# A change to a kernel

A Trainium2 kernel in Tile. Each change is traced through the code before it is run; then its result is given, and at the end why.

## The inputs

From the reference program:

~~~python
D_MODEL = 1024
BATCH = 1
SEQ = 2048
DEPTH = 1
CHUNK = 64
N_MIXERS = 3
PLE_DIM = 256
D_FF = 4 * D_MODEL
NORM_EPS = 1e-6
SSM_GROUP = 16
SSM_GROUPS = D_MODEL // SSM_GROUP
SSM_STATE = 64
DT_MIN = 1e-3
DT_MAX = 1e-1
CONV_WIDTH = 3
FOX_HEAD_DIM = 64
FOX_HEADS = D_MODEL // FOX_HEAD_DIM
Q_BLOCK = 128
N_SSM_LAYERS = len(range(0, DEPTH, N_MIXERS))
N_CONV_LAYERS = len(range(1, DEPTH, N_MIXERS))
N_FOX_LAYERS = len(range(2, DEPTH, N_MIXERS))
kernel_name = "interleaved_s5_shortconv_fox_trunk"
_drawn_inputs = setup_inputs
def setup_inputs(seed: int = 0) -> dict:
    key = jax.random.key(seed)
    ks = jax.random.split(key, 26)
    f32 = jnp.float32
    nrm = lambda k, shape, s: jax.random.normal(k, shape, f32) * s
    gain = lambda k, shape: 1.0 + 0.05 * jax.random.normal(k, shape, f32)
    ns, nc, nf = N_SSM_LAYERS, N_CONV_LAYERS, N_FOX_LAYERS
    G, P, H = SSM_GROUPS, SSM_STATE, SSM_GROUP
    lam_im_init = jnp.broadcast_to(jnp.arange(P, dtype=f32) * math.pi, (ns, G, P))
    return {
        "x": nrm(ks[0], (BATCH, SEQ, D_MODEL), 1.0),
        "p": nrm(ks[1], (DEPTH, BATCH, SEQ, PLE_DIM), 1.0),
        "norm_mix": gain(ks[2], (DEPTH, D_MODEL)),
        "norm_ffn": gain(ks[3], (DEPTH, D_MODEL)),
        "norm_ple": gain(ks[4], (DEPTH, D_MODEL)),
        "norm_final": gain(ks[5], (D_MODEL,)),
        "ssm_lam_re": -0.5 + 0.01 * jax.random.normal(ks[6], (ns, G, P), f32),
        "ssm_lam_im": lam_im_init + 0.01 * jax.random.normal(ks[7], (ns, G, P), f32),
        "ssm_log_dt": jax.random.uniform(ks[8], (ns, G), f32, math.log(DT_MIN), math.log(DT_MAX)),
        "ssm_b_re": nrm(ks[9], (ns, G, P, H), (2 * H) ** -0.5),
        "ssm_b_im": nrm(ks[10], (ns, G, P, H), (2 * H) ** -0.5),
        "ssm_c_re": nrm(ks[11], (ns, G, H, P), (2 * P) ** -0.5),
        "ssm_c_im": nrm(ks[12], (ns, G, H, P), (2 * P) ** -0.5),
        "ssm_d": nrm(ks[13], (ns, D_MODEL), 1.0),
        "ssm_w_glu": nrm(ks[14], (ns, D_MODEL, 2 * D_MODEL), D_MODEL ** -0.5),
        "conv_w_in": nrm(ks[15], (nc, D_MODEL, 3 * D_MODEL), D_MODEL ** -0.5),
        "conv_w": nrm(ks[16], (nc, CONV_WIDTH, D_MODEL), CONV_WIDTH ** -0.5),
        "conv_w_out": nrm(ks[17], (nc, D_MODEL, D_MODEL), D_MODEL ** -0.5),
        "fox_w_in": nrm(ks[18], (nf, D_MODEL, 3 * D_MODEL + FOX_HEADS), D_MODEL ** -0.5),
        "fox_b_f": 3.0 + 0.5 * jax.random.normal(ks[19], (nf, FOX_HEADS), f32),
        "fox_w_out": nrm(ks[20], (nf, D_MODEL, D_MODEL), D_MODEL ** -0.5),
        "mlp_w1": nrm(ks[21], (DEPTH, D_MODEL, D_FF), D_MODEL ** -0.5),
        "mlp_w2": nrm(ks[22], (DEPTH, D_FF, D_MODEL), D_FF ** -0.5),
        "ple_w": nrm(ks[23], (DEPTH, PLE_DIM, D_MODEL), PLE_DIM ** -0.5),
        "ple_gate_w": nrm(ks[24], (DEPTH, D_MODEL, D_MODEL), D_MODEL ** -0.5),
    }
def setup_inputs(seed=0):
    import zlib
    import numpy as np
    out = dict(_drawn_inputs(seed))
    spreads = {}
    factors = {'norm_mix': 2.73,
     'norm_ple': 26.102,
     'ssm_lam_re': 64.0,
     'ssm_log_dt': 2.669,
     'ssm_b_re': 10.042,
     'ssm_b_im': 9.838,
     'ssm_c_re': 3.74,
     'ssm_c_im': 10.011}
    for name, (base, spread) in spreads.items():
        noise = np.random.default_rng([zlib.crc32(name.encode()), seed]).standard_normal(out[name].shape)
        drawn = base * np.exp(spread * noise) if base else spread * noise
        out[name] = __import__('jax').numpy.asarray(drawn.astype(out[name].dtype))
    for name, factor in factors.items():
        out[name] = (out[name] * factor).astype(out[name].dtype)
    return out
~~~

## The kernel

This version passes the check below.

~~~python
import math
from contextlib import ExitStack
import concourse.bass as bass
import concourse.tile as tile
from concourse import mybir
from concourse.masks import make_identity
from concourse._compat import with_exitstack
F32 = mybir.dt.float32
F32R = mybir.dt.float32r
I32 = mybir.dt.int32
AF = mybir.ActivationFunctionType
ALU = mybir.AluOpType
PSUM = bass.MemoryType.PSUM
DRAM = bass.MemoryType.DRAM
P = 128
L = 2048
D = 1024
G = 64
H = 16
S = 64
T = 8
C = 128
HALF = T * C
KT = D // P
DFF = 4 * D
PLE = 256
EPS = 1e-6
NOCT = 8
MAGIC = 12582912.0
MANUAL = {mybir.EngineType.PE, mybir.EngineType.DVE, mybir.EngineType.Activation}
@with_exitstack
def trunk(
    ctx: ExitStack,
    tc: tile.TileContext,
    x: bass.AP,
    p: bass.AP,
    norm_mix: bass.AP,
    norm_ffn: bass.AP,
    norm_ple: bass.AP,
    norm_final: bass.AP,
    lam_re: bass.AP,
    lam_im: bass.AP,
    log_dt: bass.AP,
    b_re: bass.AP,
    b_im: bass.AP,
    c_re: bass.AP,
    c_im: bass.AP,
    d_skip: bass.AP,
    w_glu: bass.AP,
    w1: bass.AP,
    w2: bass.AP,
    ple_w: bass.AP,
    gate_w: bass.AP,
    out: bass.AP,
    dbg=None,
):
    nc = tc.nc
    pe, dve, act, pool, sp = nc.tensor, nc.vector, nc.scalar, nc.gpsimd, nc.sync
    def dump(name, ap):
        if dbg and name in dbg:
            sp.dma_start(out=dbg[name], in_=ap)
    xv = x[0].rearrange("(b c t) d -> b c t d", b=2, t=T)
    ov = out[0].rearrange("(b c t) d -> b c t d", b=2, t=T)
    pv = p[0, 0].rearrange("(b c t) d -> b c t d", b=2, t=T)
    def tt(o, a, b, op):
        return dve.tensor_tensor(out=o, in0=a, in1=b, op=op)
    def mul(o, a, b):
        return tt(o, a, b, ALU.mult)
    def add(o, a, b):
        return tt(o, a, b, ALU.add)
    def sub(o, a, b):
        return tt(o, a, b, ALU.subtract)
    def ts(o, a, s1, op0, s2=None, op1=None):
        if s2 is None:
            return dve.tensor_scalar(out=o, in0=a, scalar1=s1, scalar2=None, op0=op0)
        return dve.tensor_scalar(out=o, in0=a, scalar1=s1, scalar2=s2, op0=op0, op1=op1)
    def stt(o, a, s, b, op0, op1):
        return dve.scalar_tensor_tensor(out=o, in0=a, scalar=s, in1=b, op0=op0, op1=op1)
    def f32(ap):
        return ap.bitcast(F32)
    const = ctx.enter_context(tc.tile_pool(name="const", bufs=1))
    small = ctx.enter_context(tc.tile_pool(name="small", bufs=2))
    actp = ctx.enter_context(tc.tile_pool(name="actp", bufs=32))
    ps_tp = ctx.enter_context(tc.tile_pool(name="ps_tp", bufs=2, space=PSUM))
    ps_s5 = ctx.enter_context(tc.tile_pool(name="ps_s5", bufs=2, space=PSUM))
    ps_mm = ctx.enter_context(tc.tile_pool(name="ps_mm", bufs=4, space=PSUM))
    dram = ctx.enter_context(tc.tile_pool(name="dram", bufs=1, space=DRAM))
    w_d = dram.tile([NOCT, P, 8 * P], F32, name="w_d")
    v_d = dram.tile([NOCT, P, 8 * P], F32, name="v_d")
    k_d = dram.tile([G, H, 15 * H], F32, name="k_d")
    y_d = dram.tile([KT, 2, P, 512], F32, name="y_d")
    pp_d = dram.tile([2, T, P, D], F32, name="pp_d")
    ident = const.tile([P, P], F32, name="ident")
    make_identity(nc, ident)
    al = const.tile([P, 8, NOCT, 2, 2, 4], F32, name="al")
    carry = const.tile([P, 2, 32], F32, name="carry")
    dve.memset(carry, 0.0)
    g_ffn = const.tile([P, KT], F32, name="g_ffn")
    g_ple = const.tile([P, KT], F32, name="g_ple")
    def rstd_of(ss, n, name):
        v = small.tile([P, T], F32, tag="rs_v", name=f"v_{name}")[:, :n]
        ts(v, ss, 1.0 / D, ALU.mult, EPS, ALU.add)
        h = small.tile([P, T], I32, tag="rs_h", name=f"h_{name}")[:, :n]
        ts(h, v.bitcast(I32), 1, ALU.logical_shift_right)
        hf = small.tile([P, T], F32, tag="rs_f", name=f"hf_{name}")[:, :n]
        dve.tensor_copy(out=hf, in_=h)
        yi = small.tile([P, T], I32, tag="rs_i", name=f"yi_{name}")[:, :n]
        ts(yi, hf, -1.0, ALU.mult, 1597463007.0, ALU.add)
        y = yi.bitcast(F32)
        for k in range(3):
            q = small.tile([P, T], F32, tag="rs_q", name=f"q{k}_{name}")[:, :n]
            mul(q, y, y)
            stt(q, q, -0.5, v, ALU.mult, ALU.mult)
            y2 = small.tile([P, T], F32, tag=f"rs_y{k}", name=f"y{k}_{name}", bufs=4 if k == 2 else 2)[:, :n]
            stt(y2, q, 1.5, y, ALU.add, ALU.mult)
            y = y2
        return y
    def stat_loads(hb):
        tiles = []
        for t in range(T):
            for k in range(2):
                tl = actp.tile([P, 512], F32, tag="act", name=f"xld_{hb}_{t}_{k}")
                sp.dma_start(out=tl, in_=xv[hb, :, t, k * 512:(k + 1) * 512])
                tiles.append((t, k, tl))
        return tiles
    def stat_squares(hb, tiles):
        ss = small.tile([P, 2, T], F32, tag="ss", name=f"ss_{hb}")
        for t, k, tl in tiles:
            act.activation(tl, tl, AF.Square, accum_out=ss[:, k, t:t + 1])
        return ss
    def stat_rstd(hb, ss):
        s1 = small.tile([P, T], F32, tag="s1", name=f"s1_{hb}")
        add(s1, ss[:, 0], ss[:, 1])
        return rstd_of(s1[:, :], T, f"x{hb}")
    s5 = ExitStack()
    par = s5.enter_context(tc.tile_pool(name="par", bufs=1, side="right"))
    tmp = ExitStack()
    pr0 = tmp.enter_context(tc.tile_pool(name="pr0", bufs=1, side="right"))
    lamn = pr0.tile([G, 2, 2, S], F32, name="lamn")
    for d in range(2):
        sp.dma_start(out=lamn[:, 0, d], in_=lam_re[0])
        sp.dma_start(out=lamn[:, 1, d], in_=lam_im[0])
    ldt = pr0.tile([P, G], F32, name="ldt")
    sp.dma_start(out=ldt, in_=log_dt[0].partition_broadcast(P))
    bn = [pr0.tile([G, 2 * S, H], F32, name=f"bn{i}") for i in range(2)]
    cn = [pr0.tile([G, H, 2 * S], F32, name=f"cn{i}") for i in range(2)]
    for i, b in enumerate((b_re, b_im)):
        sp.dma_start(out=bn[i][:, 0:S], in_=b[0])
        pool.tensor_copy(out=bn[i][:, S:], in_=bn[i][:, 0:S])
    xs0 = stat_loads(0)
    for i, c in enumerate((c_re, c_im)):
        sp.dma_start(out=cn[i][:, :, 0:S], in_=c[0])
        pool.tensor_copy(out=cn[i][:, :, S:], in_=cn[i][:, :, 0:S])
    gmix = pr0.tile([P, D], F32, name="gmix")
    sp.dma_start(out=gmix, in_=norm_mix[0].partition_broadcast(P))
    dn = pr0.tile([H, 2, 4, 32], F32, name="dn")
    pool.memset(dn, 0.0)
    sp.dma_start(out=dn[:, 0, :, 0:H], in_=d_skip[0].rearrange("(j q h) -> j q h", q=4, h=H))
    sp.dma_start(out=dn[:, 1, :, 0:H], in_=norm_mix[0].rearrange("(j q h) -> j q h", q=4, h=H))
    gn = pr0.tile([KT, 2, P], F32, name="gn")
    sp.dma_start(out=gn[:, 0], in_=norm_ffn[0].rearrange("(k q) -> k q", q=P))
    sp.dma_start(out=gn[:, 1], in_=norm_ple[0].rearrange("(k q) -> k q", q=P))
    zpad = pr0.tile([P, KT, 7 * H], F32, name="zpad")
    pool.memset(zpad, 0.0)
    sp.dma_start(
        out=k_d[:].rearrange("(a b) h r -> (b h) a r", b=8)[:, :, 0:7 * H], in_=zpad)
    def ptile(name, shape=(P, G), dt=F32):
        return pr0.tile(list(shape), dt, name=name)
    tpl = ps_tp.tile([P, 2, G], F32, tag="tp", name="tp_lam")
    for i in range(2):
        pe.transpose(out=tpl[:, i], in_=lamn[:, i].rearrange("g d s -> g (d s)"),
                     identity=ident[0:G, 0:G])
    lam = ptile("lam", (P, 2, G))
    act.copy(lam, tpl)
    lr, li = lam[:, 0], lam[:, 1]
    tps = ps_tp.tile([P, 64], F32, tag="tp", name="tp_small")
    pe.transpose(out=tps[:, 0:16], in_=dn[:, 0].rearrange("j q h -> j (q h)"), identity=ident[0:H, 0:H])
    pe.transpose(out=tps[:, 16:32], in_=dn[:, 1].rearrange("j q h -> j (q h)"), identity=ident[0:H, 0:H])
    pe.transpose(out=tps[:, 32:40], in_=gn[:, 0], identity=ident[0:KT, 0:KT])
    pe.transpose(out=tps[:, 40:48], in_=gn[:, 1], identity=ident[0:KT, 0:KT])
    act.copy(g_ffn, tps[:, 32:40])
    act.copy(g_ple, tps[:, 40:48])
    dm = ptile("dm", (P, 2, H))
    act.copy(dm, tps[:, 0:32].rearrange("p (a b) -> p a b", a=2))
    dl = ptile("dl", (P, H))
    mul(dl, dm[:, 0], dm[:, 1])
    mask16 = ptile("mask16", (P, H))
    add(mask16, ident[:, 0:16], ident[:, 32:48])
    add(mask16, mask16, ident[:, 64:80])
    add(mask16, mask16, ident[:, 96:112])
    dg = par.tile([P, H, H], F32, name="dg")
    mul(dg, dl[:].unsqueeze(2).broadcast_to([P, H, H]), mask16[:].unsqueeze(1).broadcast_to([P, H, H]))
    LOG2E = 1.4426950408889634
    LN2_HI = 0.693145751953125
    LN2_LO = 1.4286067653301404e-06
    def exp_of(o, a, name):
        xc = ptile(f"xc_{name}")
        ts(xc, a, -87.0, ALU.max, 88.5, ALU.min)
        t = ptile(f"t_{name}")
        ts(t, xc, LOG2E, ALU.mult, MAGIC + 127.0, ALU.add)
        n = ptile(f"n_{name}")
        ts(n, t, MAGIC + 127.0, ALU.subtract)
        r = ptile(f"r_{name}")
        stt(r, n, -LN2_HI, xc, ALU.mult, ALU.add)
        stt(r, n, -LN2_LO, r, ALU.mult, ALU.add)
        q = ptile(f"q_{name}")
        ts(q, r, 1.0 / 5040, ALU.mult)
        for k in range(6, 0, -1):
            stt(q, q, 1.0 / math.factorial(k), r, ALU.add, ALU.mult)
        e = ptile(f"e_{name}", dt=I32)
        ts(e, t[:].bitcast(I32), 0x1FF, ALU.bitwise_and, 23, ALU.logical_shift_left)
        stt(o, q, 1.0, e[:].bitcast(F32), ALU.add, ALU.mult)
    dt = ptile("dt")
    exp_of(dt, ldt, "dt")
    th = ptile("th")
    mul(th, li, dt)
    la = ptile("la")
    mul(la, lr, dt)
    mag = ptile("mag")
    exp_of(mag, la, "mag")
    t_sc = ptile("t_sc")
    ts(t_sc, th, 2.0 / math.pi, ALU.mult, MAGIC, ALU.add)
    n_sc = ptile("n_sc")
    ts(n_sc, t_sc, MAGIC, ALU.subtract)
    r_sc = ptile("r_sc")
    stt(r_sc, n_sc, -1.5703125, th, ALU.mult, ALU.add)
    stt(r_sc, n_sc, -4.837512969970703e-4, r_sc, ALU.mult, ALU.add)
    stt(r_sc, n_sc, -7.549789948768648e-8, r_sc, ALU.mult, ALU.add)
    z_sc = ptile("z_sc")
    mul(z_sc, r_sc, r_sc)
    sn = ptile("sn")
    ts(sn, z_sc, -1.9515295891e-4, ALU.mult, 8.3321608736e-3, ALU.add)
    mul(sn, sn, z_sc)
    stt(sn, sn, -1.6666654611e-1, z_sc, ALU.add, ALU.mult)
    mul(sn, sn, r_sc)
    add(sn, sn, r_sc)
    cs = ptile("cs")
    ts(cs, z_sc, 2.443315711809948e-5, ALU.mult, -1.388731625493765e-3, ALU.add)
    mul(cs, cs, z_sc)
    stt(cs, cs, 4.166664568298827e-2, z_sc, ALU.add, ALU.mult)
    stt(cs, cs, -0.5, z_sc, ALU.add, ALU.mult)
    ts(cs, cs, 1.0, ALU.add)
    qi = ptile("qi", dt=I32)
    fo = ptile("fo")
    go = ptile("go")
    ts(qi, t_sc[:].bitcast(I32), 1, ALU.bitwise_and)
    dve.tensor_copy(out=fo, in_=qi)
    ts(go, fo, -1.0, ALU.mult, 1.0, ALU.add)
    t_c1 = ptile("t_c1")
    ts(t_c1, t_sc, 1.0, ALU.add)
    sg = []
    for i, src in enumerate((t_sc, t_c1)):
        si = ptile(f"si{i}", dt=I32)
        ts(si, src[:].bitcast(I32), 2, ALU.bitwise_and)
        sf = ptile(f"sf{i}")
        dve.tensor_copy(out=sf, in_=si)
        sm = ptile(f"sm{i}")
        ts(sm, sf, -1.0, ALU.mult, 1.0, ALU.add)
        sgm = ptile(f"sgm{i}")
        mul(sgm, sm, mag)
        sg.append(sgm)
    pw_r = par.tile([P, 9, G], F32, name="pw_r")
    pw_i = par.tile([P, 9, G], F32, name="pw_i")
    pool.memset(pw_r[:, 0], 1.0)
    pool.memset(pw_i[:, 0], 0.0)
    a_r, a_i = pw_r[:, 1], pw_i[:, 1]
    u1, u2, u3, u4 = ptile("u1"), ptile("u2"), ptile("u3"), ptile("u4")
    mul(u1, sn, go)
    mul(u2, cs, fo)
    mul(u3, cs, go)
    mul(u4, sn, fo)
    add(u1, u1, u2)
    add(u3, u3, u4)
    mul(a_i, u1, sg[0])
    mul(a_r, u3, sg[1])
    nr = ptile("nr")
    ts(nr, a_r, -1.0, ALU.add)
    dn1, dn2, rden = ptile("dn1"), ptile("dn2"), ptile("rden")
    mul(dn1, lr, lr)
    mul(dn2, li, li)
    add(dn1, dn1, dn2)
    dve.reciprocal(out=rden, in_=dn1)
    m1, m2, m3, m4 = ptile("m1"), ptile("m2"), ptile("m3"), ptile("m4")
    mul(m1, nr, lr)
    mul(m2, a_i, li)
    mul(m3, a_i, lr)
    mul(m4, nr, li)
    add(m1, m1, m2)
    sub(m3, m3, m4)
    c1, c2 = ptile("c1"), ptile("c2")
    mul(c1[0:S], m1[0:S], rden[0:S])
    mul(c1[S:P], m3[S:P], rden[S:P])
    stt(c2[0:S], m3[0:S], -1.0, rden[0:S], ALU.mult, ALU.mult)
    mul(c2[S:P], m1[S:P], rden[S:P])
    z1 = par.tile([P, G + 1, H], F32, name="z1")
    z2 = par.tile([P, G, H], F32, name="z2")
    y1 = par.tile([P, G, H], F32, name="y1")
    y2 = par.tile([P, G, H], F32, name="y2")
    zt = pr0.tile([P, G, H], F32, name="zt")
    zm = z1[:, 0:G]
    pool.memset(z1[:, G], 0.0)
    def dup_t(src_of, i, hh):
        ps = ps_mm.tile([P, 8, G], F32, tag="mm", name=f"bc_{i}_{hh}")
        for h in range(8):
            pe.transpose(out=ps[:, h], in_=src_of(hh * 8 + h), identity=ident[0:G, 0:G])
        return ps[:].rearrange("p h g -> p g h")
    for i, (cc, dst) in enumerate(((c1, zm), (c2, zt))):
        for hh in range(2):
            ps = dup_t(lambda h: bn[i][:, :, h], i, hh)
            hs = slice(hh * 8, hh * 8 + 8)
            mul(dst[:, :, hs], cc[:].unsqueeze(2).broadcast_to([P, G, 8]), ps)
    add(zm, zm, zt)
    mul(zm, zm, gmix[:].rearrange("p (g h) -> p g h", h=H))
    act.activation(z2[0:S], z1[S:P, 0:G], AF.Copy, scale=-1.0)
    act.activation(z2[S:P], z1[0:S, 0:G], AF.Copy)
    for hh in range(2):
        hs = slice(hh * 8, hh * 8 + 8)
        ps = dup_t(lambda h: cn[0][:, h, :], 2, hh)
        act.activation(y1[0:S, :, hs], ps[0:S], AF.Copy)
        act.activation(y2[S:P, :, hs], ps[S:P], AF.Copy, scale=-1.0)
        ps = dup_t(lambda h: cn[1][:, h, :], 3, hh)
        act.activation(y1[S:P, :, hs], ps[S:P], AF.Copy, scale=-1.0)
        act.activation(y2[0:S, :, hs], ps[0:S], AF.Copy, scale=-1.0)
    for lo, n in ((1, 1), (2, 2), (4, 4)):
        q1 = pr0.tile([P, 4, G], F32, tag="q1", name=f"q1_{lo}", bufs=2)[:, :n]
        q2 = pr0.tile([P, 4, G], F32, tag="q2", name=f"q2_{lo}", bufs=2)[:, :n]
        q3 = pr0.tile([P, 4, G], F32, tag="q3", name=f"q3_{lo}", bufs=2)[:, :n]
        q4 = pr0.tile([P, 4, G], F32, tag="q4", name=f"q4_{lo}", bufs=2)[:, :n]
        ar, ai = pw_r[:, 1:n + 1], pw_i[:, 1:n + 1]
        br = pw_r[:, lo:lo + 1].broadcast_to([P, n, G])
        bi = pw_i[:, lo:lo + 1].broadcast_to([P, n, G])
        mul(q1, ar, br)
        mul(q2, ai, bi)
        mul(q3, ar, bi)
        mul(q4, ai, br)
        sub(pw_r[:, lo + 1:lo + 1 + n], q1, q2)
        add(pw_i[:, lo + 1:lo + 1 + n], q3, q4)
    def pair(k, kind, r):
        return al[:, k, :, kind, r]
    sq = [small.tile([P, NOCT, 4], F32, name=f"sq{i}", bufs=1) for i in range(2)]
    for e in range(2):
        ls = slice(e * S, e * S + S)
        pr = pw_r[ls, 8].rearrange("p (o i e) -> p e o i", e=2, i=4)[:, e]
        pi = pw_i[ls, 8].rearrange("p (o i e) -> p e o i", e=2, i=4)[:, e]
        pool.tensor_copy(out=pair(0, 0, 0)[ls], in_=pr)
        pool.tensor_copy(out=pair(0, 1, 0)[ls], in_=pi)
    for k in range(8):
        r, i_ = pair(k, 0, 0), pair(k, 1, 0)
        pool.tensor_copy(out=pair(k, 0, 1), in_=r)
        pool.tensor_scalar(out=pair(k, 1, 1), in0=i_, scalar1=-1.0, scalar2=None, op0=ALU.mult)
        if k < 7:
            pool.tensor_tensor(out=sq[0], in0=r, in1=r, op=ALU.mult)
            pool.tensor_tensor(out=sq[1], in0=i_, in1=i_, op=ALU.mult)
            pool.tensor_tensor(out=pair(k + 1, 0, 0), in0=sq[0], in1=sq[1], op=ALU.subtract)
            pool.tensor_tensor(out=sq[0], in0=r, in1=i_, op=ALU.mult)
            pool.tensor_scalar(out=pair(k + 1, 1, 0), in0=sq[0], scalar1=2.0, scalar2=None, op0=ALU.mult)
    tmp.close()
    class Octet:
        def __init__(self, o, hb, sb, nb, rstd, sink):
            self.o, self.hb, self.sb, self.nb, self.rstd, self.sink = o, hb, sb, nb, rstd, sink
            self.g0, self.nm = 8 * o, f"{hb}_{o}"
        def tile(self, name, shape, tag=None):
            tag = tag or name
            return self.sb.tile(list(shape), F32, tag=tag, name=f"{name}_{self.nm}", bufs=self.nb.get(tag, 1))
        def norm(self):
            o = self.o
            xl = self.tile("xl", (P, T, P))
            sp.dma_start(out=xl, in_=xv[self.hb, :, :, o * P:(o + 1) * P])
            self.xn = self.tile("xn", (P, 8, T, H))
            for t in range(T):
                act.activation(self.xn[:, :, t], xl[:, t].rearrange("p (g h) -> p g h", h=H), AF.Copy,
                               scale=self.rstd[:, t:t + 1])
            if self.hb:
                self.wm = self.tile("wm", (P, 8, P))
                sp.dma_start(out=self.wm[:].rearrange("p g m -> p (g m)"), in_=w_d[o])
        def turn(self):
            self.u = self.tile("u", (P, 8, C))
            for k in range(2):
                ps = ps_tp.tile([P, 4, C], F32, tag="tp", name=f"tpu_{self.nm}_{k}")
                for j in range(4):
                    pe.transpose(out=ps[:, j], in_=self.xn[:, 4 * k + j].rearrange("p t h -> p (t h)"),
                                 identity=ident)
                act.copy(self.u[:, 4 * k:4 * k + 4], ps)
        def powers(self, pw, sl):
            return pw[:, sl, self.g0:self.g0 + 8].rearrange("p k g -> p g k").unsqueeze(3).broadcast_to([P, 8, 8, H])
        def spread(self, z):
            return z[:, self.g0:self.g0 + 8].unsqueeze(2).broadcast_to([P, 8, 8, H])
        def make_w(self):
            rv = slice(7, None, -1)
            gm = self.tile("gm", (P, 8, 8, H))
            ga = self.tile("ga", (P, 8, 8, H))
            mul(gm, self.powers(pw_r, rv), self.spread(z1))
            mul(ga, self.powers(pw_i, rv), self.spread(z2))
            add(gm, gm, ga)
            self.gm = gm
        def turn_w(self):
            gm = self.gm
            self.wm = self.tile("wm", (P, 8, P))
            for k in range(2):
                ps = ps_tp.tile([P, 4, P], F32, tag="tp", name=f"tpw_{self.nm}_{k}")
                for j in range(4):
                    pe.transpose(out=ps[:, j], in_=gm[:, 4 * k + j].rearrange("p s h -> p (s h)"),
                                 identity=ident)
                act.copy(self.wm[:, 4 * k:4 * k + 4], ps)
            sp.dma_start(out=w_d[self.o], in_=self.wm[:].rearrange("p g m -> p (g m)"))
        def make_v(self):
            o, g0 = self.o, self.g0
            self.vm = vm = self.tile("vm", (P, 8, 8, H))
            if self.hb:
                sp.dma_start(out=vm[:].rearrange("p g k h -> p (g k h)"), in_=v_d[o])
            else:
                va = self.tile("va", (P, 8, 8, H), tag="ga")
                mul(vm, self.powers(pw_r, slice(1, 9)), self.spread(y1))
                mul(va, self.powers(pw_i, slice(1, 9)), self.spread(y2))
                add(vm, vm, va)
                sp.dma_start(out=v_d[o], in_=vm[:].rearrange("p g k h -> p (g k h)"))
        def make_k(self):
            o, g0 = self.o, self.g0
            if self.hb == 0:
                vm = self.vm
                kp = ps_mm.tile([P, 2, P], F32, tag="mm", name=f"kp_{self.nm}")
                for j in range(2):
                    for q in range(4):
                        g = g0 + 4 * j + q
                        lhs = z1[:, g:g + 2].rearrange("p g h -> p (g h)")
                        qs = slice(32 * q, 32 * q + 32)
                        pe.matmul(out=kp[qs, j, 0:H], lhsT=lhs, rhs=y1[:, g], start=True, stop=True,
                                  tile_position=(0, 32 * q))
                        pe.matmul(out=kp[qs, j, H:P], lhsT=lhs,
                                  rhs=vm[:, 4 * j + q, 0:7].rearrange("p k h -> p (k h)"), start=True, stop=True,
                                  tile_position=(0, 32 * q))
                kt = self.tile("kt", (P, 2, P))
                act.copy(kt, kp)
                add(kt[:, :, 0:H], kt[:, :, 0:H], dg[:, 2 * o:2 * o + 2])
                for q in range(4):
                    sp.dma_start(
                        out=k_d[g0:g0 + 8].rearrange("(j q) h r -> q h j r", q=4)[q, :, :, 7 * H:],
                        in_=kt[32 * q:32 * q + H])
            self.mm = self.tile("mm", (P, 8, P))
            for s in range(T):
                sp.dma_start(
                    out=self.mm[s * H:(s + 1) * H],
                    in_=k_d[g0:g0 + 8].rearrange("g h r -> h g r")[:, :, (7 - s) * H:(7 - s) * H + P])
        def sums(self):
            self.xs = self.tile("xs", (P, 2, 4, C))
            sr = [ps_s5.tile([P, 4, C], F32, tag="s5", name=f"s{c}_{self.nm}") for c in range(2)]
            for c in range(2):
                for i in range(4):
                    for e in range(2):
                        pe.matmul(out=sr[c][e * S:(e + 1) * S, i], lhsT=self.wm[:, 2 * i + e, c * S:(c + 1) * S],
                                  rhs=self.u[:, 2 * i + e], start=True, stop=True)
                act.copy(self.xs[:, c], sr[c])
        def scan(self):
            xs, o, i0 = self.xs, self.o, 4 * self.o
            self.es = es = self.tile("es", (P, 2, 4, C))
            tm = self.tile("tm", (P, 16 * (C // 2)))
            def amul(k, src, n):
                t_ = tm[:, :16 * n].rearrange("p (a n) -> p a n", n=n)
                a_ = al[:, k, o].rearrange("p a r i -> p (a r i)").unsqueeze(2).broadcast_to([P, 16, n])
                s_ = src.rearrange("p r i c -> p (r i) c").unsqueeze(1).broadcast_to([P, 2, 8, n])
                mul(t_, a_, s_)
                t4 = tm[:, :16 * n].rearrange("p (a r i n) -> p a r i n", a=2, r=2, i=4)
                return t4[:, 0], t4[:, 1, ::-1]
            for k in range(6 if self.hb else 7):
                l = 1 << k
                t1, t2 = amul(k, xs[:, :, :, l - 1::2 * l], C // (2 * l))
                yield
                dst = xs[:, :, :, 2 * l - 1::2 * l]
                add(dst, dst, t1)
                yield
                add(dst, dst, t2)
                yield
            e0 = es[:, :, :, 0:1]
            cr = carry[:, :, i0:i0 + 4].unsqueeze(3)
            pool.tensor_copy(out=e0, in_=cr)
            if self.hb == 0:
                pool.tensor_copy(out=cr, in_=xs[:, :, :, C - 1:C])
            for k in range(6, -1, -1):
                l = 1 << k
                t1, t2 = amul(k, es[:, :, :, 0::2 * l], C // (2 * l))
                yield
                dst = es[:, :, :, l::2 * l]
                add(dst, t1, xs[:, :, :, l - 1::2 * l])
                yield
                add(dst, dst, t2)
                yield
        def stack(self):
            xs, es = self.xs, self.es
            dd = xs[:].rearrange("p r i c -> p (r i c)").rearrange("p (i e c) -> p i e c", i=4, e=2)
            for e in range(2):
                for c in range(2):
                    act.copy(dd[c * S:(c + 1) * S, :, e], es[e * S:(e + 1) * S, c])
            self.dd = dd.rearrange("p i e c -> p (i e) c")
        def outs(self):
            self.ym = self.tile("ym", (P, T, P), tag="xn" if self.hb else "ym")
            for k in range(2):
                ps = ps_mm.tile([P, 4, T, H], F32, tag="mm", name=f"y_{self.nm}_{k}")
                for j in range(4):
                    gl = 4 * k + j
                    o_ = ps[:, j].rearrange("p t h -> p (t h)")
                    pe.matmul(out=o_, lhsT=self.dd[:, gl], rhs=self.vm[:, gl].rearrange("p k h -> p (k h)"),
                              start=True, stop=False)
                    pe.matmul(out=o_, lhsT=self.u[:, gl], rhs=self.mm[:, gl], start=False, stop=True)
                act.activation(self.ym[:, :, 64 * k:64 * k + 64].rearrange("p t (g h) -> p g t h", h=H), ps,
                               AF.Gelu_apprx_tanh)
        def back(self):
            for k in range(2):
                ps = ps_tp.tile([P, 4, C], F32, tag="tp", name=f"tpy_{self.nm}_{k}")
                for j in range(4):
                    pe.transpose(out=ps[:, j], in_=self.ym[:, 4 * k + j], identity=ident)
                self.sink(self.o, k, ps[:].rearrange("p t c -> p (t c)"))
    def together(gens):
        gens = list(gens)
        while gens:
            gens = [g for g in gens if next(g, StopIteration) is not StopIteration]
    ah, al_ = {}, {}
    def new_act(kt, th, nm):
        ah[kt, th] = actp.tile([P, 512], F32R, tag="act", name=f"ah_{nm}_{kt}_{th}")
        al_[kt, th] = actp.tile([P, 512], F32R, tag="act", name=f"al_{nm}_{kt}_{th}")
        return ah[kt, th], al_[kt, th]
    def split(h_, l_, src):
        act.copy(h_, src)
        sub(l_, src, f32(h_))
    def sink0(kt, th, ps):
        h_, l_ = new_act(kt, th, "y0")
        split(h_[:], l_[:], ps)
    class Ple:
        wh, wl = {}, {}
        def __init__(self, hb, th):
            self.hb, self.th, self.nm = hb, th, f"{hb}_{th}"
        @classmethod
        def weights(cls):
            for k in range(2):
                for dh in range(2):
                    raw = actp.tile([P, 512], F32, tag="act", name=f"plw_{k}_{dh}")
                    sp.dma_start(out=raw, in_=ple_w[0, k * P:(k + 1) * P, dh * 512:(dh + 1) * 512])
                    cls.wh[k, dh] = actp.tile([P, 512], F32R, tag="act", name=f"plwh_{k}_{dh}")
                    cls.wl[k, dh] = actp.tile([P, 512], F32R, tag="act", name=f"plwl_{k}_{dh}")
                    split(cls.wh[k, dh][:], cls.wl[k, dh][:], raw)
        def load(self):
            self.pl = [actp.tile([P, 2, PLE], F32, tag="act", name=f"pl_{self.nm}_{j}") for j in range(2)]
            for j in range(2):
                sp.dma_start(out=self.pl[j], in_=pv[self.hb, :, 4 * self.th + 2 * j:4 * self.th + 2 * j + 2])
        def turn(self):
            self.h, self.lo = [], []
            for k in range(2):
                ps = ps_mm.tile([P, 4, C], F32, tag="mm", name=f"tpp_{self.nm}_{k}")
                for t in range(4):
                    pe.transpose(out=ps[:, t], in_=self.pl[t // 2][:, t % 2, k * P:(k + 1) * P], identity=ident)
                h_ = actp.tile([P, 512], F32R, tag="act", name=f"ph_{self.nm}_{k}")
                f_ = actp.tile([P, 512], F32, tag="act", name=f"pf_{self.nm}_{k}")
                pf = ps[:].rearrange("p t c -> p (t c)")
                act.copy(h_, pf)
                act.copy(f_, pf)
                self.h.append(h_)
                self.lo.append(f_)
        def rest(self):
            for k in range(2):
                l_ = actp.tile([P, 512], F32R, tag="act", name=f"plo_{self.nm}_{k}")
                sub(l_, self.lo[k], f32(self.h[k][:]))
                self.lo[k] = l_
        def product(self):
            wh, wl = self.wh, self.wl
            for t in range(4):
                cs_ = slice(t * C, t * C + C)
                for dh in range(2):
                    ps = ps_mm.tile([P, 512], F32, tag="mm", name=f"pp_{self.nm}_{t}_{dh}")
                    for k in range(2):
                        pe.matmul(out=ps, lhsT=self.h[k][:, cs_], rhs=wh[k, dh], start=k == 0, stop=False)
                        pe.matmul(out=ps, lhsT=self.h[k][:, cs_], rhs=wl[k, dh], start=False, stop=False)
                        pe.matmul(out=ps, lhsT=self.lo[k][:, cs_], rhs=wh[k, dh], start=False, stop=k == 1)
                    o_ = sp0.tile([P, 512], F32, tag="po", name=f"po_{self.nm}_{t}_{dh}", bufs=2)
                    act.copy(o_, ps)
                    sp.dma_start(out=pp_d[self.hb, 4 * self.th + t, :, dh * 512:(dh + 1) * 512], in_=o_)
    sp0 = s5.enter_context(tc.tile_pool(name="s5p", bufs=1, side="right"))
    nb0 = dict(u=4, vm=4, mm=3, xs=4, es=2, tm=2, xl=2)
    NP = NOCT // 2
    ples = [Ple(j // 2, j % 2) for j in range(4)]
    with tc.manual_schedule(engines=MANUAL):
        rs0 = stat_rstd(0, stat_squares(0, xs0))
        octs = [Octet(o, 0, sp0, nb0, rs0, sink0) for o in range(NOCT)]
        pairs = [octs[2 * k:2 * k + 2] for k in range(NP)]
        def each(k, *names):
            if 0 <= k < NP:
                for name in names:
                    for q in pairs[k]:
                        getattr(q, name)()
        for q in pairs[0]:
            q.make_w()
            q.norm()
            q.turn()
            q.turn_w()
            q.sums()
        Ple.weights()
        xs1 = stat_loads(1)
        for k in range(NP + 1):
            each(k - 1, "stack", "outs")
            each(k, "make_v")
            if k + 1 < NP:
                pairs[k + 1][0].make_w()
            each(k - 1, "back")
            each(k, "make_k")
            each(k + 1, "norm", "turn")
            if k + 1 < NP:
                pairs[k + 1][0].turn_w()
                pairs[k + 1][1].make_w()
                pairs[k + 1][1].turn_w()
            each(k + 1, "sums")
            for j in (2 * k - 2, 2 * k - 1):
                if 0 <= j < 4:
                    ples[j].product()
            for j in (2 * k, 2 * k + 1):
                if j < 4:
                    ples[j].load()
                    ples[j].turn()
            if k == 0:
                ss1 = stat_squares(1, xs1)
            if k < NP:
                together(q.scan() for q in pairs[k])
            if k == 0:
                rs1 = stat_rstd(1, ss1)
            for j in (2 * k, 2 * k + 1):
                if j < 4:
                    ples[j].rest()
    dump("ah", f32(ah[0, 0][:]))
    dump("al", f32(al_[0, 0][:]))
    s5.close()
    if dbg:
        return
    xp = ctx.enter_context(tc.tile_pool(name="xp", bufs=8, reuse_waits="tile"))
    rawp = ctx.enter_context(tc.tile_pool(name="rawp", bufs=3, side="right", reuse_waits="tile"))
    wp = ctx.enter_context(tc.tile_pool(name="wp", bufs=22, side="right", reuse_waits="tile"))
    tp_ = ctx.enter_context(tc.tile_pool(name="tp_", bufs=3, reuse_waits="tile"))
    xt = {}
    def load_x(hb):
        for t in range(T):
            xt[hb, t] = xp.tile([P, D], F32, tag="x", name=f"x{hb}_{t}")
            sp.dma_start(out=xt[hb, t], in_=xv[hb, :, t])
    load_x(0)
    def tmp_tile(nm, n=512):
        return tp_.tile([P, 512], F32, tag="t", name=nm)[:, :n]
    def weight(srcs, nm):
        raw = rawp.tile([P, 512], F32, tag="raw", name=f"raw_{nm}")
        w = 512 // len(srcs)
        for i, src in enumerate(srcs):
            sp.dma_start(out=raw[:, i * w:(i + 1) * w] if len(src.shape) == 2
                         else raw[:].rearrange("p (a b) -> p a b", a=src.shape[1]), in_=src)
        h_ = wp.tile([P, 512], F32R, tag="w", name=f"wh_{nm}")
        l_ = wp.tile([P, 512], F32R, tag="w", name=f"wl_{nm}")
        split(h_[:], l_[:], raw)
        return h_, l_
    def mm3(ps, lh, ll, rh, rl, first, last):
        pe.matmul(out=ps, lhsT=lh, rhs=rh, start=first, stop=False)
        pe.matmul(out=ps, lhsT=lh, rhs=rl, start=False, stop=False)
        pe.matmul(out=ps, lhsT=ll, rhs=rh, start=False, stop=last)
    def half_rstd(hb, th, nm):
        ss = small.tile([P, 2, 4], F32, tag="ss2", name=f"ss_{nm}")
        for t in range(4):
            for k in range(2):
                junk = tmp_tile(f"jk_{nm}_{t}_{k}")
                act.activation(junk, xt[hb, 4 * th + t][:, k * 512:(k + 1) * 512], AF.Square,
                               accum_out=ss[:, k, t:t + 1])
        s1 = small.tile([P, 4], F32, tag="ss1", name=f"s1_{nm}")
        add(s1, ss[:, 0], ss[:, 1])
        return rstd_of(s1[:, :], 4, nm)
    def transposed(hb, th, gain, nm):
        for k in range(KT):
            ps = ps_tp.tile([P, 4, C], F32, tag="tp", name=f"tpx_{nm}_{k}_{th}")
            for t in range(4):
                pe.transpose(out=ps[:, t], in_=xt[hb, 4 * th + t][:, k * P:(k + 1) * P], identity=ident)
            h_, l_ = new_act(k, th, nm)
            pf = ps[:].rearrange("p t c -> p (t c)")
            act.activation(h_, pf, AF.Copy, scale=gain[:, k:k + 1])
            stt(l_, pf, gain[:, k:k + 1], f32(h_[:]), ALU.mult, ALU.subtract)
    def glu(hb, between, mid=lambda: None):
        wv = w_glu[0].rearrange("(k q) (s m) -> k q s m", q=P, s=2)
        def piece(blk, k):
            return weight([wv[k, :, :, blk * 256:blk * 256 + 256]], f"glu_{hb}_{blk}_{k}")
        def finish_step(blk, t, ps):
            sg_ = tmp_tile(f"sg_{hb}_{blk}_{t}", 256)
            act.activation(sg_, ps[:, 1], AF.Tanh, scale=0.5)
            m_ = tmp_tile(f"gm_{hb}_{blk}_{t}", 256)
            stt(m_, sg_, 1.0, ps[:, 0], ALU.add, ALU.mult)
            xd = xt[hb, t][:, blk * 256:blk * 256 + 256]
            stt(xd, m_, 0.5, xd, ALU.mult, ALU.add)
        last = None
        wt = [piece(0, k) for k in range(KT)]
        mid()
        for blk in range(4):
            nxt = []
            for t in range(T):
                between(0)
                ps = ps_mm.tile([P, 2, 256], F32, tag="mm", name=f"glu_{hb}_{blk}_{t}")
                pf = ps[:].rearrange("p s m -> p (s m)")
                cs_ = slice((t % 4) * C, (t % 4) * C + C)
                for k in range(KT):
                    mm3(pf, ah[k, t // 4][:, cs_], al_[k, t // 4][:, cs_], wt[k][0], wt[k][1], k == 0, k == KT - 1)
                if last:
                    finish_step(*last)
                last = blk, t, ps
                between(1)
                if blk < 3:
                    ks = (t,) if t < 3 else range(3, KT) if t == T - 1 else ()
                    nxt += [piece(blk + 1, k) for k in ks]
            wt = nxt
        finish_step(*last)
    def mlp(hb, ap_):
        for th in range(2):
            transposed(hb, th, g_ffn, f"f{hb}")
        rs2 = []
        for th in range(2):
            r = half_rstd(hb, th, f"f{hb}_{th}")
            r2 = small.tile([P, 4], F32, tag="r2", name=f"r2_{hb}_{th}", bufs=4)
            mul(r2, r, r)
            rs2.append(r2)
        NG = DFF // 256
        def up(g):
            at = {}
            wt = [weight([w1[0, 2 * k * P:2 * (k + 1) * P, g * 256:(g + 1) * 256].rearrange("(a q) f -> q a f", q=P)],
                         f"w1_{hb}_{g}_{k}") for k in range(KT // 2)]
            for f in range(2):
                for th in range(2):
                    ps = ps_mm.tile([P, 512], F32, tag="mm", name=f"up_{hb}_{g}_{f}_{th}")
                    for k in range(KT):
                        o_ = (k % 2) * 256 + f * P
                        wh_, wl_ = (w[:, o_:o_ + P] for w in wt[k // 2])
                        mm3(ps, wh_, wl_, ah[k, th], al_[k, th], k == 0, k == KT - 1)
                    r = ap_.tile([P, 512], F32, tag="ra", name=f"r_{hb}_{g}_{f}_{th}", bufs=4)
                    act.activation(r, ps, AF.Relu)
                    a_ = ap_.tile([P, 512], F32, tag="ra", name=f"a_{hb}_{g}_{f}_{th}", bufs=4)
                    stt(a_, ps, 0.0, r, ALU.max, ALU.mult)
                    h_ = ap_.tile([P, 512], F32R, tag="at", name=f"ath_{hb}_{g}_{f}_{th}")
                    l_ = ap_.tile([P, 512], F32R, tag="at", name=f"atl_{hb}_{g}_{f}_{th}")
                    split(h_[:], l_[:], a_)
                    at[f, th] = h_, l_
            return at
        def down(g, at):
            wt = {(f, dh): weight([w2[0, g * 256 + f * P:g * 256 + (f + 1) * P, dh * 512:(dh + 1) * 512]],
                                  f"w2_{hb}_{g}_{f}_{dh}") for dh in range(2) for f in range(2)}
            for t in range(T):
                cs_ = slice((t % 4) * C, (t % 4) * C + C)
                for dh in range(2):
                    ps = ps_mm.tile([P, 512], F32, tag="mm", name=f"dn_{hb}_{g}_{t}_{dh}")
                    for f in range(2):
                        h_, l_ = at[f, t // 4]
                        mm3(ps, h_[:, cs_], l_[:, cs_], wt[f, dh][0], wt[f, dh][1], f == 0, f == 1)
                    xd = xt[hb, t][:, dh * 512:(dh + 1) * 512]
                    stt(xd, ps, rs2[t // 4][:, t % 4:t % 4 + 1], xd, ALU.mult, ALU.add)
        prev = up(0)
        for g in range(NG):
            nxt = up(g + 1) if g + 1 < NG else None
            down(g, prev)
            prev = nxt
    def gate(hb, ap_):
        rs3 = []
        for th in range(2):
            transposed(hb, th, g_ple, f"g{hb}")
            r = half_rstd(hb, th, f"g{hb}_{th}")
            r2 = small.tile([P, 4], F32, tag="r2", name=f"r3_{hb}_{th}", bufs=4)
            ts(r2, r, 0.5, ALU.mult)
            rs3.append(r2)
        for dh in range(2):
            wt = [weight([gate_w[0, k * P:(k + 1) * P, dh * 512:(dh + 1) * 512]], f"gw_{hb}_{dh}_{k}")
                  for k in range(KT)]
            for t in range(T):
                cs_ = slice((t % 4) * C, (t % 4) * C + C)
                pp = ap_.tile([P, 512], F32, tag="at", name=f"ppl_{hb}_{dh}_{t}")
                sp.dma_start(out=pp, in_=pp_d[hb, t, :, dh * 512:(dh + 1) * 512])
                ps = ps_mm.tile([P, 512], F32, tag="mm", name=f"gt_{hb}_{dh}_{t}")
                for k in range(KT):
                    mm3(ps, ah[k, t // 4][:, cs_], al_[k, t // 4][:, cs_], wt[k][0], wt[k][1], k == 0, k == KT - 1)
                sg_ = tmp_tile(f"gs_{hb}_{dh}_{t}")
                act.activation(sg_, ps, AF.Tanh, scale=rs3[t // 4][:, t % 4:t % 4 + 1])
                stt(pp, sg_, 1.0, pp, ALU.add, ALU.mult)
                xd = xt[hb, t][:, dh * 512:(dh + 1) * 512]
                stt(xd, pp, 0.5, xd, ALU.mult, ALU.add)
                if dh == 1:
                    finish(hb, t)
    def finish(hb, t):
        xd = xt[hb, t]
        ss = small.tile([P, 2], F32, tag="ss3", name=f"ss_o{hb}_{t}")
        for k in range(2):
            junk = tmp_tile(f"jk_o{hb}_{t}_{k}")
            act.activation(junk, xd[:, k * 512:(k + 1) * 512], AF.Square, accum_out=ss[:, k:k + 1])
        s1 = small.tile([P, 1], F32, tag="s13", name=f"s1_o{hb}_{t}")
        add(s1, ss[:, 0:1], ss[:, 1:2])
        r = rstd_of(s1[:, :], 1, f"o{hb}_{t}")
        for k in range(2):
            ks = slice(k * 512, (k + 1) * 512)
            stt(xd[:, ks], xd[:, ks], r[:, 0:1], g_fin[:, ks], ALU.mult, ALU.mult)
            sp.dma_start(out=ov[hb, :, t, ks], in_=xd[:, ks])
    sb1 = ExitStack()
    sp1 = sb1.enter_context(tc.tile_pool(name="s5q", bufs=1, reuse_waits="tile"))
    def sink1(kt, th, ps):
        st = sp1.tile([P, 512], F32, tag="st", name=f"st_{kt}_{th}", bufs=2)
        act.copy(st, ps)
        sp.dma_start(out=y_d[kt, th], in_=st)
    nb1 = dict(u=2, xs=2)
    o1 = [Octet(o, 1, sp1, nb1, rs1, sink1) for o in range(NOCT)]
    plan = {}
    def scan_part(o, n):
        if not hasattr(o1[o], "gen"):
            o1[o].gen = o1[o].scan()
        for _ in range(n):
            next(o1[o].gen, None)
    for o in range(NOCT):
        b_ = 1 + 13 * o // 4
        for at_, ph_, what in ((b_ - 1, 1, "norm"), (b_, 0, "turn"), (b_ + 1, 0, "sums"), (b_ + 1, 1, "make_v"),
                               (b_ + 1, 1, "make_k"), (b_ + 1, 1, 13), (b_ + 2, 1, 13), (b_ + 3, 1, 99),
                               (b_ + 3, 1, "stack"), (b_ + 5, 0, "outs"), (b_ + 5, 1, "back")):
            plan.setdefault((at_, ph_), []).append((o, what))
    step = [0]
    def mixer1(ph_):
        for o, what in plan.get((step[0], ph_), []):
            if isinstance(what, int):
                scan_part(o, what)
            else:
                getattr(o1[o], what)()
        step[0] += ph_
    with tc.manual_schedule(engines=MANUAL):
        glu(0, mixer1)
        while step[0] <= max(plan)[0]:
            mixer1(0)
            mixer1(1)
    sb1.close()
    ap_ = ctx.enter_context(tc.tile_pool(name="ap_", bufs=16, reuse_waits="tile"))
    g_fin = ap_.tile([P, D], F32, name="g_fin", bufs=1)
    sp.dma_start(out=g_fin, in_=norm_final.partition_broadcast(P))
    mlp(0, ap_)
    gate(0, ap_)
    load_x(1)
    def load_y(th):
        for k in range(KT):
            raw = rawp.tile([P, 512], F32, tag="raw", name=f"raw_y_{k}_{th}")
            sp.dma_start(out=raw, in_=y_d[k, th])
            h_, l_ = new_act(k, th, "y1")
            split(h_[:], l_[:], raw)
    load_y(0)
    glu(1, lambda ph_: None, lambda: load_y(1))
    mlp(1, ap_)
    gate(1, ap_)
_INS = ['x', 'p', 'norm_mix', 'norm_ffn', 'norm_ple', 'norm_final', 'ssm_lam_re', 'ssm_lam_im',
        'ssm_log_dt', 'ssm_b_re', 'ssm_b_im', 'ssm_c_re', 'ssm_c_im', 'ssm_d', 'ssm_w_glu',
        'mlp_w1', 'mlp_w2', 'ple_w', 'ple_gate_w']
_OUTS = [((1, 2048, 1024), 'float32')]
def kernel(**inputs):
    import numpy as _np
    import concourse.bacc as _bacc
    import concourse.tile as _tile
    from concourse import mybir as _mybir
    from concourse.bass_utils import run_bass_kernel_spmd as _run
    nc = _bacc.Bacc("TRN2", target_bir_lowering=False, num_devices=1)
    arrays, args = {}, []
    for name in _INS:
        a = _np.ascontiguousarray(inputs[name])
        arrays[f"in_{name}_dram"] = a
        args.append(nc.dram_tensor(f"in_{name}_dram", a.shape, _mybir.dt.from_np(a.dtype), kind="ExternalInput").ap())
    for i, (shape, dtype) in enumerate(_OUTS):
        dt = _mybir.dt.from_np(_np.dtype(dtype))
        args.append(nc.dram_tensor(f"out_{i}_dram", shape, dt, kind="ExternalOutput").ap())
    with _tile.TileContext(nc) as tc:
        trunk(tc, *args)
    r = _run(nc, [arrays], core_ids=[0])
    return r.results[0]["out_0_dram"]
~~~

## The check

Each version is built for the chip and then run in the instruction-level simulator with its race detector on. The run must end, and the outputs must be finite and agree with the reference within bounds. A version can fail by a data race, a semaphore race, a deadlock, NaN or inf, wrong values, a read of memory that it has not written, or a refusal by the build. The simulator fills memory that was never written with NaN and refuses most reads of bytes that still belong to an earlier tile. Tile gives a tile its slot at its first write; tiles of one tag take their slots in the order in which the code first writes them, while other ready work may be reordered; a deadlock over slots is found when the kernel is built.

## Change 1, to the kernel above

~~~diff
--- before.py
+++ after.py
@@ -146,11 +146,11 @@
     cn = [pr0.tile([G, H, 2 * S], F32, name=f"cn{i}") for i in range(2)]
     for i, b in enumerate((b_re, b_im)):
         sp.dma_start(out=bn[i][:, 0:S], in_=b[0])
-        pool.tensor_copy(out=bn[i][:, S:], in_=bn[i][:, 0:S])
+        act.copy(bn[i][:, S:], bn[i][:, 0:S])
     xs0 = stat_loads(0)
     for i, c in enumerate((c_re, c_im)):
         sp.dma_start(out=cn[i][:, :, 0:S], in_=c[0])
-        pool.tensor_copy(out=cn[i][:, :, S:], in_=cn[i][:, :, 0:S])
+        act.copy(cn[i][:, :, S:], cn[i][:, :, 0:S])
     gmix = pr0.tile([P, D], F32, name="gmix")
     sp.dma_start(out=gmix, in_=norm_mix[0].partition_broadcast(P))
     dn = pr0.tile([H, 2, 4, 32], F32, name="dn")
@@ -573,7 +573,7 @@
                     act.copy(o_, ps)
                     sp.dma_start(out=pp_d[self.hb, 4 * self.th + t, :, dh * 512:(dh + 1) * 512], in_=o_)
     sp0 = s5.enter_context(tc.tile_pool(name="s5p", bufs=1, side="right"))
-    nb0 = dict(u=4, vm=4, mm=3, xs=4, es=2, tm=2, xl=2)
+    nb0 = dict(u=4, vm=4, mm=3, xs=4, es=2, tm=2, wm=2, kt=2, ym=2)
     NP = NOCT // 2
     ples = [Ple(j // 2, j % 2) for j in range(4)]
     with tc.manual_schedule(engines=MANUAL):
@@ -585,43 +585,51 @@
                 for name in names:
                     for q in pairs[k]:
                         getattr(q, name)()
-        for q in pairs[0]:
-            q.make_w()
-            q.norm()
-            q.turn()
-            q.turn_w()
-            q.sums()
+        pairs[0][0].make_w()
+        pairs[0][0].norm()
+        pairs[0][0].turn_w()
+        pairs[0][0].turn()
+        pairs[0][1].make_w()
+        pairs[0][0].sums()
+        pairs[0][1].norm()
+        pairs[0][1].turn_w()
+        pairs[0][1].turn()
+        pairs[0][1].sums()
         Ple.weights()
         xs1 = stat_loads(1)
         for k in range(NP + 1):
-            each(k - 1, "stack", "outs")
+            each(k - 1, "stack")
+            more = k + 1 < NP
+            if more:
+                pairs[k + 1][0].make_w()
+            if k:
+                pairs[k - 1][0].outs()
+            if more:
+                pairs[k + 1][0].turn_w()
+            if k:
+                pairs[k - 1][1].outs()
             each(k, "make_v")
-            if k + 1 < NP:
-                pairs[k + 1][0].make_w()
+            if more:
+                pairs[k + 1][1].make_w()
             each(k - 1, "back")
             each(k, "make_k")
-            each(k + 1, "norm", "turn")
-            if k + 1 < NP:
-                pairs[k + 1][0].turn_w()
-                pairs[k + 1][1].make_w()
+            if more:
                 pairs[k + 1][1].turn_w()
-            each(k + 1, "sums")
-            for j in (2 * k - 2, 2 * k - 1):
-                if 0 <= j < 4:
-                    ples[j].product()
-            for j in (2 * k, 2 * k + 1):
-                if j < 4:
-                    ples[j].load()
-                    ples[j].turn()
+            js = (2 * k - 2, 2 * k - 1) if k in (1, 2) else ()
+            for j in js:
+                ples[j].load()
+                ples[j].turn()
+            for j in js:
+                ples[j].rest()
+            each(k + 1, "norm", "turn", "sums")
+            for j in js:
+                ples[j].product()
             if k == 0:
                 ss1 = stat_squares(1, xs1)
             if k < NP:
                 together(q.scan() for q in pairs[k])
             if k == 0:
                 rs1 = stat_rstd(1, ss1)
-            for j in (2 * k, 2 * k + 1):
-                if j < 4:
-                    ples[j].rest()
     dump("ah", f32(ah[0, 0][:]))
     dump("al", f32(al_[0, 0][:]))
     s5.close()
~~~

### Trace

**Step 1. The hunks.**
- Setup: four duplicate copies into `bn[i][:, S:]` and `cn[i][:, :, S:]` go from `pool.tensor_copy` to `act.copy`.
- `nb0`: `xl` drops from 2 slots to 1; `wm`, `kt` and `ym` each rise from 1 to 2 (pool `s5p`).
- Prologue: the first pair is written out by hand, with `turn_w` before `turn` and `pairs[0][1].make_w()` before the first `sums`.
- Main loop: `outs`, `make_w` and `turn_w` are interleaved, and both `turn_w` calls of pair k+1 now precede its `norm`, `turn` and `sums`.
- `Ple` work: load and turn move from iterations 0 and 1 to iterations 1 and 2. `rest` now follows directly, and `product` runs at the end of the same iteration. This touches tag `act` of `actp` (32 slots), tag `mm` in PSUM, and `po`.

**Step 2. The copies on ScalarE.** Each operand is F32 in SBUF on 64 partitions, starting at partition 0. The destination half is disjoint from the source half. The source is written by the preceding `sp.dma_start`, and that dependency is tracked by Tile. The Trainium skill's ScalarE page lists a plain copy among this engine's operations. The readers, `dup_t(...)`, come later under the same names. Legal and ordered.

**Step 3. Space.** Do five more KiB fit? One 4 KiB tile is removed from `xl`; two of 4 KiB are added for `wm` and `ym`, and one of 1 KiB for `kt`.
- `s5p`: 4096-byte slots are u4, vm4, mm3, xs4, es2, tm2, wm2, ym2, xl1, xn1, gm1, ga1, which is 27, or 110592. With kt 2048 and po 4096 this is 116736.
- `par`: 1024 + 2304 + 2304 + 4160 + 3 × 4096 = 22080.
- `const`: 512 + 4096 + 256 + 32 + 32 = 4928.
- `small`, rounded to 32 bytes per tile: 1408.
- `actp`: 32 × 2048 = 65536.

The sum is 210688 bytes. The skill's SBUF page leaves about 208 KiB, or 212992. The later phase of the kernel, which is unchanged, holds more. `xp` is 32768, `rawp` 6144, `wp` 45056, `tp_` 6144 and `s5q` 11 × 4096 + 4096 = 49152. With the shared 71872 that makes 211136. The new sum is below a sum that already builds.

**Step 4. Slots of `s5p`.** A first write is safe if every use of the tile it displaces stands earlier in the code.
- `xl`, one slot: `norm` of octet 1 displaces octet 0's tile, whose eight `act.activation` reads are finished in octet 0's `norm`.
- `xn`, one slot: octet 0's `turn` precedes octet 1's `norm`. In the loop `each(k + 1, "norm", "turn", "sums")` runs norm for both octets and then turn for both. The second `xn` is thus written on ACT before the first `turn` appears. PE transposes `xn` of the first octet into two `ps_tp` tiles, which need no later ACT step if both slots are free. The previous users of `tp`, `back` and `turn_w`, are drained by ACT or DVE before that point. The first `xn` can therefore be released while ACT waits.
- `gm`: `pairs[k + 1][0].turn_w()` precedes `pairs[k + 1][1].make_w()`.
- `wm`, two slots: at k=0 octets 2 and 3 displace 0 and 1, whose `sums` stand in the prologue.
- `ym`, two slots: both `outs` of a pair fit before `back`.
- `kt`, `mm`, `vm`, `u`, `xs`: a pair at a time, with `stack` and `outs` of pair k-1 before `make_k` of pair k and before pair k+1's `turn`.

Nothing in this pool closes a cycle.

**Step 5. Tag `act`, start of the loop.** `xs0` takes 16 tiles, released by `stat_squares(0, xs0)`. `Ple.weights()` leaves 4 `wh` and 4 `wl` live until the last `product`. `xs1` takes 16 and is released by `stat_squares(1, xs1)` at k=0. With no `Ple` loads at k=0, the count is 24 and then falls to 8.

**Step 6. Iteration k=1.** `each(0, "back")` calls `sink0` twice per octet, and `new_act` makes two tiles each time: 2 octets × 2 × 2 = 8. These `ah`/`al_` tiles are read only in `glu(0, mixer1)`, far below. Live: 8 + 8 = 16. `js = (0, 1)`: after both turns there are two `h_` and two `f_` per object, 8 more, so 24. `rest` adds each `l_` and then releases an `f_`, with a peak of 25. `product` then frees all eight `h_` and `l_`. Back to 16.

**Step 7. Iteration k=2.** `each(1, "back")` brings octets 2 and 3: 8 more tiles, so 16 `ah`/`al_` and 8 weights, 24 live. `js = (2, 3)`.
- `ples[2].load()`: 26. Its turn writes `h_`, `f_` for k=0 (28). The k=1 transposes finish with both `pl` tiles, and `h_`, `f_` follow, giving 28 after release.
- `ples[3].load()`: 30. Turn for k=0: 32. PE's transposes for k=1 read both `pl` tiles before the `act.copy` that first writes the next `h_`, so two slots return (30) and the last pair makes 32.

All 32 slots are now taken: 16 + 8 + 4 `h_` + 4 `f_`. Turning itself just fits.

**Step 8. `rest` at k=2.** Next comes `ples[2].rest()`: `l_ = actp.tile(...)` is first written by `sub(l_, self.lo[k], f32(self.h[k][:]))`. It needs a 33rd slot. Can another engine free one while DVE waits?
- `f_` of k=0 is read by this very `sub`; the other three `f_` by later `sub`s on DVE, in fixed order under `tc.manual_schedule(engines=MANUAL)`.
- `h_` tiles are last read in `product`, whose third matmul reads `self.lo[k]`, the tile still waiting.
- `wh` and `wl` are also needed by `product` of objects 2 and 3, on PE behind the same matmul.
- The 16 `ah`/`al_` tiles are read in `glu`, later still on PE.

No release is reachable. The slot wait depends on the instruction that is waiting.

**Step 9. Was this count lower before?** The earlier order turned objects 2 and 3 at k=1, with only 8 `ah`/`al_` tiles live: 8 + 8 + 8 = 24, leaving eight slots for `rest`. For objects 0 and 1 at k=0 the 32 slots were full only until `stat_squares(1, xs1)`, which preceded `rest`. The moved block meets one more pair's activations.

**Step 10. Remaining places.** In `product`, `lo[k]` would be written before it is read, and `pp_d` blocks are covered by j=0..3. No race or unwritten read appears.

**Step 11. Weighing.** Space and operands hold. The fault is the `l_` of `ples[2].rest()` at k=2, a 33rd live tile of tag `act` with 32 slots, on every schedule, since the engines' orders are fixed. A deadlock over slots is expected, found when the kernel is built.

Verdict before the run: it deadlocks (chance of passing: 4 in 100).

### Result

The version deadlocked.

~~~text
DeadlockException: Deadlock detected!
Tile es_0_6_2423 (needed by I-2469, InstTensorCopy from kernel.py::475) is waiting for a slot of tag 'es' of pool 's5p' (bufs=2); all of that tag's slots are held by es_0_4_2167, es_0_5_2170.
Tile plo_1_0_0_1909 (needed by I-1910, InstTensorTensor from kernel.py::66) is waiting for a slot of tag 'act' of pool 'actp' (bufs=32); all of that tag's slots are held by ah_y0_0_0_1158, ah_y0_0_1_1167, ah_y0_1_0_1176, ah_y0_1_1_1185, ah_y0_2_0_1754, ah_y0_2_1_1763, ah_y0_3_0_1772, ah_y0_3_1_1781, al_y0_0_0_1159, al_y0_0_1_1168, al_y0_1_0_1177, al_y0_1_1_1186, al_y0_2_0_1755, al_y0_2_1_1764, al_y0_3_0_1773, al_y0_3_1_1782, pf_1_0_0_1875, pf_1_0_1_1884, pf_1_1_0_1897, pf_1_1_1_1906, ph_1_0_0_1874, ph_1_0_1_1883, ph_1_1_0_1896, ph_1_1_1_1905, plwh_0_0_673, plwh_0_1_679, plwh_1_0_685, plwh_1_1_ [cut]
If the tiles on a line above must be live at the same time, raise bufs= for their tag or give some of them another tag.
  line 869, in kernel: with _tile.TileContext(nc) as tc:
~~~

## Trying a fix

Step 8 found it: plo_1_0_0 is the `l_` of `ples[2].rest()` at k=2, a 33rd tile of tag `act` (bufs=32), with both turns already done. DVE stalls there, so es_0_6 waits behind unfinished scans. Resting each object before loading the next removes the cycle.

~~~diff
--- before.py
+++ after.py
@@ -620,5 +620,4 @@
                 ples[j].load()
                 ples[j].turn()
-            for j in js:
                 ples[j].rest()
             each(k + 1, "norm", "turn", "sums")
~~~

At k=2, object 2 rests with a peak of 29 and keeps 28; object 3's load and turn reach 32. Its first `l_` still needs a slot, but `product` of object 2 frees four, and everything before that product on PE and ACT is independent of the waiting DVE instruction. The risk is this exact fit, or a fault hidden behind the deadlock. Later `back` calls fit, because the weights are released by then. Chance of passing: 88 in 100.

The patched version passed the check.

The run confirms the cure: the same slots suffice once object 2's `rest` stands before object 3's load, though the patched version was not run on a chip. It gives up turning both objects before any `rest`; at k=2 object 3's first `l_` on DVE now waits for object 2's `product` on PE. The change otherwise stays whole. Object 3's exact fit at k=2 leaves no spare slot. No further place needs the same mend.

## Why change 1 failed

A first write that needs a slot must have a release reachable without itself. The rule comes from the check's slot terms and the fixed engine orders of `tc.manual_schedule(engines=MANUAL)`. Before the change, the same `rest` lines were protected by loading at k=0 and k=1, with the squares ahead of `rest`. In the patched version the release comes from `product` of object 2, whose operands are all written before the wait.

On a chip. The build stops while the instructions are being ordered, so no program exists and nothing reaches a chip.

The trace in hindsight. The forecast of a deadlock was right; steps 7 and 8 decided it, and their count agrees with the message. Two remarks elsewhere are inexact and change no count: in step 1, `product` is not last in its iteration, since `together(q.scan() for q in pairs[k])` follows it, and in step 6 the `ah` tiles are also read by the `sub(l_, src, f32(h_))` of `split`, not only in `glu`. Step 8's closed cycle depended on both turns standing before the first `rest`, as the patched version shows. Its pass also means that the check accepts the space, the ScalarE copies and the `s5p` slot counts of steps 2 to 4, which it keeps.

To carry over. When a block that allocates from a shared tag moves, recount the tiles live at its new place, including those whose last reader stands after the loop. Where a first write finds every slot held, check that some release does not depend on that write in any way, such as through data, through the order in which the tag's tiles are first written or through the fixed order of an engine; the release may stand later in the code.
